# A change to a kernel

A Trainium2 kernel in raw Bass. Each change is traced through the code before it is run; then its result is given, and at the end why.

## The inputs

From the reference program:

~~~python
D_MODEL = 1024
BATCH = 1
SEQ = 256
DEPTH = 2
N_A_LAYERS = DEPTH // 2
N_B_LAYERS = DEPTH - N_A_LAYERS
N_DENSE = (DEPTH + 1) // 2
N_MOE = DEPTH // 2
RMS_EPS = 1e-6
A_HEADS = 4
A_INNER = D_MODEL
A_HEAD_DIM = A_INNER // A_HEADS
A_CONV = 4
A_CHUNK = 64
B_HEADS = 16
B_HEAD_DIM = D_MODEL // B_HEADS
B_KV_GROUPS = 4
B_REP = B_HEADS // B_KV_GROUPS
CMP_LEN = 32
CMP_STRIDE = 16
CMP_HIDDEN = 256
SEL_BLOCK = 64
SEL_TOPN = 16
WINDOW = 512
NSA_Q_BLOCK = 32
FORCED_SCORE = 1e4
FFN_DENSE = 2816
N_EXPERTS = 8
TOP_K = 2
FFN_EXPERT = 3584
FFN_TOKEN_BLOCK = 128
kernel_name = "yoco_mlstm_nsa_moe_block"
_drawn_inputs = setup_inputs
def setup_inputs(seed: int = 0) -> dict:
    key = jax.random.key(seed)
    ks = jax.random.split(key, 24)
    f32 = jnp.float32
    def nrm(k, shape, s):
        return jax.random.normal(k, shape, f32) * s
    D = D_MODEL
    HD = B_HEADS * B_HEAD_DIM
    GD = B_KV_GROUPS * B_HEAD_DIM
    i_bias = nrm(ks[4], (N_A_LAYERS, A_HEADS), 0.1)
    f_bias = jnp.linspace(3.0, 6.0, A_HEADS, dtype=f32)[None, :] + nrm(ks[5], (N_A_LAYERS, A_HEADS), 0.1)
    return {
        "x": nrm(ks[0], (BATCH, SEQ, D), 1.0),
        "norm_mix": 1.0 + nrm(ks[1], (DEPTH, D), 0.02),
        "norm_ffn": 1.0 + nrm(ks[2], (DEPTH, D), 0.02),
        "a_w_in": nrm(ks[3], (N_A_LAYERS, D, 4 * A_INNER + 2 * A_HEADS), D ** -0.5),
        "a_b_gate": jnp.concatenate([i_bias, f_bias], axis=-1),
        "a_conv": nrm(ks[6], (N_A_LAYERS, A_CONV, 2 * A_INNER), A_CONV ** -0.5),
        "a_norm_h": 1.0 + nrm(ks[7], (N_A_LAYERS, A_INNER), 0.02),
        "a_w_out": nrm(ks[8], (N_A_LAYERS, A_INNER, D), A_INNER ** -0.5),
        "norm_kv": 1.0 + nrm(ks[9], (D,), 0.02),
        "b_w_kv": nrm(ks[10], (D, 6 * GD), D ** -0.5),
        "b_cmp_pos": nrm(ks[11], (CMP_LEN, 2, B_HEAD_DIM), 0.02),
        "b_cmp_w1": nrm(ks[12], (2, CMP_LEN * B_HEAD_DIM, CMP_HIDDEN), (CMP_LEN * B_HEAD_DIM) ** -0.5),
        "b_cmp_w2": nrm(ks[13], (2, CMP_HIDDEN, B_HEAD_DIM), CMP_HIDDEN ** -0.5),
        "b_w_q": nrm(ks[14], (N_B_LAYERS, D, HD + 3 * B_HEADS), D ** -0.5),
        "b_b_gate": nrm(ks[15], (N_B_LAYERS, 3 * B_HEADS), 0.02),
        "b_w_out": nrm(ks[16], (N_B_LAYERS, HD, D), HD ** -0.5),
        "f_w_gu": nrm(ks[17], (N_DENSE, D, 2 * FFN_DENSE), D ** -0.5),
        "f_w_down": nrm(ks[18], (N_DENSE, FFN_DENSE, D), FFN_DENSE ** -0.5),
        "m_router": nrm(ks[19], (N_MOE, D, N_EXPERTS), D ** -0.5),
        "m_w_gu": nrm(ks[20], (N_MOE, N_EXPERTS, D, 2 * FFN_EXPERT), D ** -0.5),
        "m_w_down": nrm(ks[21], (N_MOE, N_EXPERTS, FFN_EXPERT, D), FFN_EXPERT ** -0.5),
        "norm_final": 1.0 + nrm(ks[22], (D,), 0.02),
    }
def setup_inputs(seed=0):
    import zlib
    import numpy as np
    out = dict(_drawn_inputs(seed))
    spreads = {}
    factors = {'norm_kv': 2.724, 'b_cmp_pos': 3.321, 'b_b_gate': 5.025, 'norm_final': 2.824}
    for name, (base, spread) in spreads.items():
        noise = np.random.default_rng([zlib.crc32(name.encode()), seed]).standard_normal(out[name].shape)
        drawn = base * np.exp(spread * noise) if base else spread * noise
        out[name] = __import__('jax').numpy.asarray(drawn.astype(out[name].dtype))
    for name, factor in factors.items():
        out[name] = (out[name] * factor).astype(out[name].dtype)
    return out
~~~

## The kernel

This version passes the check below. Parts that the changes do not touch are left out, as marked.

~~~python
import concourse.bass as bass
from concourse import mybir
from contextlib import ExitStack
P = 128
D, T = 1024, 256
NT, KD = T // P, D // P
HA, DA = 4, 256
HB, DB, G, R = 16, 64, 4, 4
NC_, CL, CS = 15, 32, 16
CH = 256
FD, NE, FE = 2816, 8, 3584
EPS = 1e-6
# ... lines 13 to 15 left out
SLOT = 2048
RAW, SPLIT = 7, 4
UP_SLOTS, DOWN_SLOTS = 28, 14
JOB_SLOTS = UP_SLOTS + DOWN_SLOTS
PAIRS, PAIRS_MAX = NE // 2, NE // 2 + 4
CAP_B = 64
# ... lines 22 to 24 left out
AHEAD = 3
SC = 4
TURN = 4
C_GAIN = 0
C_CONV = C_GAIN + 56
# ... lines 30 to 35 left out
C_END = C_WS + KD * WS
def trunk(nc, x, packed, wts, moe, norm_ffn1, norm_final, out):
    F32, FR, I32 = mybir.dt.float32, mybir.dt.float32r, mybir.dt.int32
# ... lines 39 to 42 left out
    def sb(name, shape, dt=F32, at=None):
        size = 4
        for n in shape[1:]:
            size *= n
        if at is None:
            at = edge[0]
            edge[0] = (at + size + 31) // 32 * 32
        return nc.alloc_sbuf_tensor_at(name, list(shape), dt, offset=at), at
    raw, raw_at = sb("raw", [P, RAW, SLOT])
    w_hi, _ = sb("w_hi", [P, SPLIT, SLOT], FR)
    w_lo, _ = sb("w_lo", [P, RAW, SLOT], FR, raw_at)
    xs, _ = sb("xs", [P, NT, D])
    xn, xn_at = sb("xn", [P, NT, D])
    ht_hi, ht_at = sb("ht_hi", [P, KD, T], FR)
    ht_lo, _ = sb("ht_lo", [P, KD, T], FR)
    at_hi, a0 = sb("at_hi", [P, 22 * T], FR)
    at_lo, _ = sb("at_lo", [P, 22 * T], FR)
    arena_end = edge[0]
    sg, sg_at = sb("sg", [P, NT, 512])
    av, _ = sb("av", [P, NT, 512])
    pk, pk_at = sb("pk", [P, C_END])
# ... lines 64 to 70 stand in the diff
    rows, _ = sb("rows", [4, 8, T], F32, sg_at)
    o = a0
    qk, _ = sb("qk", [P, 16, T], F32, o); o += 16 * T * 4
    va, _ = sb("va", [P, NT, HA, DA + 1], F32, o); o += NT * HA * (DA + 1) * 4
    og, _ = sb("og", [P, NT, D], F32, o); o += NT * D * 4
    wd, _ = sb("wd", [P, HA, 384], F32, o); o += HA * 384 * 4
    pd, _ = sb("pd", [P, 2, 384], F32, o); o += 2 * 384 * 4
    nsel, _ = sb("nsel", [4, HA, P], F32, o); o += HA * P * 4
    assert o <= arena_end
    o = a0
    kt, _ = sb("kt", [P, 2, G, T], F32, o); o += 2 * G * T * 4
    vv, _ = sb("vv", [P, NT, 2, G * DB], F32, o); o += NT * 2 * G * DB * 4
    qt, _ = sb("qt", [P, 8, T], F32, o); o += 8 * T * 4
    ct_at = o
    ct, _ = sb("ct", [P, 2, G, T], F32, o); o += 2 * G * T * 4
    xf_at = o
    xf, _ = sb("xf", [P, XW], F32, o); o += (XW * 4 + 31) // 32 * 32
    hidt, _ = sb("hidt", [P, 2, 2, G * NC_], F32, o); o += 4 * G * NC_ * 4
    vbd, _ = sb("vbd", [P, G, R * DB], F32, o); o += G * R * DB * 4
    dat, _ = sb("dat", [P, NT, T], F32, o); o += NT * T * 4
    att, _ = sb("att", [P, 2, 2, 32], F32, o); o += 128 * 4
    gat, _ = sb("gat", [P, NT, 48], F32, o); o += 96 * 4
    coef, _ = sb("coef", [P, 2, 32], F32, o); o += 64 * 4
    assert o <= arena_end, (o, arena_end)
    xc_hi, _ = sb("xc_hi", [P, XW], FR, ct_at)
    xc_lo, _ = sb("xc_lo", [P, XW], FR, sg_at)
    hid, _ = sb("hid", [G * NC_, 2, CH], F32, small_at)
    sc, _ = sb("sc", [P, SC, 512], F32, xf_at)
    ptg = [sb("pt_even", [P, 4, R, P], F32, sg_at)[0], sb("pt_odd", [P, 4, R, P], F32, ct_at)[0]]
    pc, _ = sb("pc", [P, HB, 32], F32, small_at)
    hg_hi, _ = sb("hg_hi", [P, NT, D], FR, a0 + 28 * P * 4)
    hg_lo, _ = sb("hg_lo", [P, NT, D], FR, a0 + 22 * T * 4 + 28 * P * 4)
    junk, _ = sb("junk", [P, NT, D], F32, a0)
    pct, _ = sb("pct", [P, NT, 512], F32, xn_at)
# ... lines 105 to 110 stand in the diff
    cval, _ = sb("cval", [P, NT, NC_])
# ... lines 112 to 123 stand in the diff
    gatej, _ = sb("gatej", [P, NT, COLS])
    consts, _ = sb("consts", [P, 4])
    stats, _ = sb("stats", [P, 64])
    cmx, _ = sb("cmx", [P, 2, HB])
    kc, _ = sb("kc", [P, G, 48])
    big8, _ = sb("big8", [P, 2, NT * NE * NE], F32, dcb_at)
    lgt, _ = sb("lgt", [P, NT, P], F32, dcb_at)
# ... lines 131 to 139 stand in the diff
        return ctx.enter_context(nc.semaphore(name))
    landed = [sem(f"landed{i}") for i in range(RAW)]
    s_hi, s_lo, s_used, s_hh = sem("hi_ready"), sem("lo_ready"), sem("slot_used"), sem("half_hi_ready")
# ... lines 143 to 146 left out
    s_const = sem("constants_ready")
# ... lines 148 to 151 left out
    s_y, s_xu = sem("y_ready"), sem("x_updated")
# ... lines 153 to 161 left out
    s_g, s_silu, s_u, s_mul = sem("gate_half"), sem("silu_done"), sem("up_half"), sem("act_done")
# ... lines 163 to 177 left out
    s_lgt, s_lgc = sem("logits_turned"), sem("logits_copied")
    s_selm, s_rank, s_tab = sem("chosen"), sem("ranked"), sem("jobs_ready")
    s_sel, s_gs, s_sgc = sem("one_hot"), sem("places"), sem("places_copied")
# ... lines 181 to 197 stand in the diff
    def cmp_tile(i):
        return FIRST_T if i == 0 else 1 - FIRST_T
# ... lines 200 to 203 left out
    def tile_ready(engine, sem_, c, t, n):
        if t == 0:
            engine.wait_ge(sem_, c + 1)
        else:
            engine.wait_ge(s_used, n + 1)
    def up_slot(c, h, u, paired):
        return (3 if paired else 2) * (2 * c + h) + u
    def column(job):
        return slice(job, job + 1) if isinstance(job, int) else bass.ds(job, 1)
    def down_slot(d, paired):
        return 3 * d + 2 if paired else d
    def scatter_banks(late):
        return (6, 7, 5, 2) if late else (6, 7, 1, 5)
    block = ctx.enter_context(nc.Block())
    @block.sync
    def _(sp):
        def load(n, src, base=0, off=0):
            if base or n >= RAW:
                sp.wait_ge(s_used, off + n - RAW + 1)
            sp.dma_start(raw[:, n % RAW, :], src).then_inc(landed[n % RAW], 16)
        sp.dma_start(xs[:, 0, :], x[0, 0:P, :]).then_inc(s_x[0], 16)
# ... lines 225 to 264 left out
    def _(pool):
        n = [0]
        g = nc.gpsimd
        def step(ins):
            n[0] += 1
            ins.then_inc(s_pc, 1)
            pool.wait_ge(s_pc, n[0])
        step(g.memset(ident[:], 0.0))
        step(g.affine_select(out=ident[:], in_=ident[:], compare_op=ALU.not_equal, fill=1.0, base=0,
                             pattern=[[-1, P]], channel_multiplier=1))
# ... lines 275 to 279 left out
        step(g.affine_select(out=nsel[:], in_=nsel[:], compare_op=ALU.not_equal, fill=-1.0, base=0,
                             pattern=[[-1, HA], [0, P]], channel_multiplier=1))
        step(g.memset(tri_mask[:], 0.0))
        step(g.affine_select(out=tri_mask[:, 0:P], in_=tri_mask[:, 0:P], compare_op=ALU.is_ge, fill=NEG,
                             base=0, pattern=[[1, P]], channel_multiplier=-1))
# ... lines 285 to 299 left out
        for t in range(NT):
            step(g.iota(cval[:, t, :], [[CS, NC_]], base=CL - 1 - t * P, channel_multiplier=-1,
                        allow_small_or_imprecise_dtypes=True))
            step(g.affine_select(out=cval[:, t, :], in_=cval[:, t, :], compare_op=ALU.is_ge, fill=NEG,
                                 base=t * P - (CL - 1), pattern=[[-CS, NC_]], channel_multiplier=1))
# ... lines 305 to 307 left out
            step(g.affine_select(out=cval[:, t, :], in_=cval[:, t, :], compare_op=ALU.is_ge, fill=0.0,
                                 base=t * P - (CL - 1), pattern=[[-CS, NC_]], channel_multiplier=1))
        step(g.memset(tri1[:], 1.0))
        step(g.affine_select(out=tri1[:], in_=tri1[:], compare_op=ALU.is_gt, fill=0.0, base=0,
                             pattern=[[1, P]], channel_multiplier=-1))
        step(g.memset(tri8[:], 1.0))
        step(g.affine_select(out=tri8[:], in_=tri8[:], compare_op=ALU.is_gt, fill=0.0, base=0,
                             pattern=[[1, NE], [-1, NE]], channel_multiplier=0))
        step(g.iota(slot_iota[:], [[1, P]], base=0, channel_multiplier=0, allow_small_or_imprecise_dtypes=True))
        g.iota(iot[:], [[1, NE]], base=0, channel_multiplier=0, allow_small_or_imprecise_dtypes=True).then_inc(s_const, 1)
# ... lines 318 to 321 left out
        pool.wait_ge(s_xu, 8)
        for t in range(NT):
# ... lines 324 to 333 stand in the diff
        pool.wait_ge(s_hidt, 1)
        g.memset(pc[:], 0.0).then_inc(s_const, 1)
# ... lines 336 to 348 left out
    def _(act):
        a = nc.scalar.activation
        done = [0]
        def split_to(m):
            while done[0] <= min(m, N0 - 1 + TURN):
                n = done[0]
                act.wait_ge(landed[n % RAW], 16 * (n // RAW + 1))
                if n >= SPLIT:
                    act.wait_ge(s_used, n - SPLIT + 1)
                a(w_hi[:, n % SPLIT, :], raw[:, n % RAW, :], ACT.Copy).then_inc(s_hi, 1)
# ... lines 359 to 367 left out
        def square(i, t, updates=None, dst=xn):
# ... lines 369 to 373 left out
        def squares(i, updates=None, dst=xn):
            for t in range(NT):
                square(i, t, updates, dst)
        def tile_high(t, gain, base, banks, pairs=range(4)):
# ... lines 378 to 383 left out
        def ht_high(p, gain, base, dst=ht_hi, banks=(0, 1, 2, 3)):
# ... lines 385 to 585 left out
        def gained_high(t):
            act.wait_ge(s_hgx, t + 1)
            a(hg_hi[:, t, :], xn[:, t, :], ACT.Copy).then_inc(s_hgh, 1)
# ... lines 589 to 592 left out
        act.wait_ge(s_xu, 11)
        a(xn[:, 1, 0:512], xs[:, 1, 0:512], ACT.Square, accum_out=stats[:, 20:21]).then_inc(s_sqh, 1)
        act.wait_ge(s_xu, 12)
        a(xn[:, 1, 512:D], xs[:, 1, 512:D], ACT.Square, accum_out=stats[:, 13:14]).then_inc(s_sq, 1)
        tile_high(1, 6, 24, (4, 5, 2, 7), (2, 3))
        for t in range(NT):
            act.wait_ge(s_lgt, t + 1)
            a(lgt[0:2 * NE, t, :], B[3 * t][0:2 * NE, 0:P], ACT.Copy).then_inc(s_lgc, 1)
        act.wait_ge(s_le, 1)
        a(rt[:, 2, :], rt[:, 1, :], ACT.Exp).then_inc(s_lex, 1)
        split_to(N0 + 2)
        gained_high(1)
        split_to(N0 - 1 + TURN)
# ... lines 606 to 616 stand in the diff
            a(selt[:, k, :], B[6][:, 0:2 * P], ACT.Copy).then_inc(s_sgc, 1)
# ... lines 618 to 654 stand in the diff
                    split(last + AHEAD)
                    used(last)
                    act.wait_ge(s_mul, (i + up_plus) * 7 + (12 + c))
                    a(sg[:, 0, :], B[0][:, :], ACT.Silu).then_inc(s_silu, 1)
                    if c:
                        high_a(c - 1, up_plus)
# ... lines 661 to 712 stand in the diff
        act.wait_ge(s_tab, 1)
        rounds = act.value_load(tab[0:1, 0:1], min_val=PAIRS - 1, max_val=PAIRS_MAX - 1)
        def both_phases(i):
            phase(i, N0 + UP_SLOTS, 1, 0, 0, 3, i * 2 + 2)
            phase(i, N0 + UP_SLOTS + JOB_SLOTS, 0, 1, 1, 3, i * 2 + 3)
# ... lines 718 to 723 left out
        for n in range(4):
            t, half = divmod(n, 2)
            w = slice(half * 512, half * 512 + 512)
            act.wait_ge(s_xu, rounds * 8 + (17 + n))
# ... lines 728 to 730 left out
    def _(dve):
        v = nc.vector
        done, ch = [0], [0]
        def split_to(m):
            while done[0] <= min(m, N0 - 1 + TURN):
                n = done[0]
                dve.wait_ge(s_hi, n + 1)
                v.tensor_tensor(w_lo[:, n % RAW, :], raw[:, n % RAW, :], w_hi[:, n % SPLIT, :].bitcast(F32),
                                ALU.subtract).then_inc(s_lo, 1)
# ... lines 740 to 747 left out
        def step(ins):
            ch[0] += 1
            ins.then_inc(s_dc, 1)
            dve.wait_ge(s_dc, ch[0])
# ... lines 752 to 786 left out
        first = slice(0, SLOT // 2), slice(SLOT // 2, SLOT)
# ... lines 788 to 1100 left out
        def job_tables(part):
# ... lines 1102 to 1151 left out
            elif part == 9:
                spread(gatej, r[9], 1, NE - 1, early)
            elif part == 10:
                spread(gatej, r[9], NE, 4, late)
                step(v.tensor_tensor(r[6], r[6], cap.rearrange("p (o e) -> p o e", o=1).broadcast_to([P, NT, NE]),
                                     ALU.subtract))
# ... lines 1158 to 1188 stand in the diff
                dst = slice(4 * c * P, (4 * c + 4) * P)
                v.tensor_tensor(at_lo[:, dst], B[4 + c % 2][:, :], at_hi[:, dst].bitcast(F32), ALU.subtract).then_inc(s_tpl, 1)
            def product_a(c):
                dve.wait_ge(s_used, i * (2 * JOB_SLOTS) + (first + up_slot(c, 1, 1, paired) + 1))
# ... lines 1193 to 1224 stand in the diff
                    split(last + AHEAD)
                    if c:
# ... lines 1227 to 1247 stand in the diff
                if gather is not None:
                    if m == gather:
# ... lines 1250 to 1272 stand in the diff
                    dve.wait_ge(s_scat, i * 8 + (4 * down + n + 1))
                    dve.wait_ge(s_xu, i * 8 + (4 * down + 9 + n))
                    xv = xs[:, t, half * 512:(half + 1) * 512]
                    v.tensor_tensor(xv, xv, B[bank][:, :], ALU.add).then_inc(s_xu, 1)
                    if up is not None:
                        split(length - 1 + min(AHEAD + n, TURN))
# ... lines 1279 to 1300 left out
    def _(pe):
        mm = nc.tensor.matmul
        def mm3(out_, sh, sl, mh, ml, first, last):
            mm(out_, sh, mh, start=first, stop=False)
            mm(out_, sh, ml, start=False, stop=False)
            return mm(out_, sl, mh, start=False, stop=last)
# ... lines 1307 to 1339 left out
        def features(n, bank, fresh=None, hi=ht_hi, lo=ht_lo):
# ... lines 1341 to 1349 left out
        def wide(n, b, banks, kt0, nkt, first, last, sem_, hi=hth, lo=htl, fresh=None):
# ... lines 1351 to 1360 left out
        def down(n, banks, kt0, first, last, hi=hth, lo=htl, fresh=None):
# ... lines 1362 to 1373 left out
        def down_two(n, banks, kt0, first, last, turns, fresh=None):
# ... lines 1375 to 1393 left out
        def small_features(bank, fresh=None):
# ... lines 1395 to 1668 left out
        def logits(t, ks):
            for k in ks:
                fresh_tile(5, t, k)
                to = B[3 * t][0:2 * NE, 0:P]
# ... lines 1673 to 1687 left out
        mm(B[1][:, 2 * NE:4 * NE], ones[:], rt[:, 5, :], start=True, stop=True).then_inc(s_rank, 1)
        def gather(h, bank, job, first=False):
            pe.wait_ge(s_sel, job * 2 + 2)
# ... lines 1691 to 1699 left out
        def places(job):
            for t in range(NT):
                mm(B[6][:, 2 * P:2 * P + 1], sel_oh[:, t, :].bitcast(F32), gatej[:, t, column(job)], start=t == 0, stop=t == 1)
            for t in range(NT):
                ins = nc.tensor.transpose(B[6][:, t * P:(t + 1) * P], sel_oh[:, t, :].bitcast(F32), ident[:])
            ins.then_inc(s_gs, 1)
        def gather_t(h, bank, job):
            pe.wait_ge(s_gr, job * 2 + (h + 1))
# ... lines 1708 to 1762 stand in the diff
        for h in range(2):
            gather_t(h, B[4 + h], 0)
        pe.wait_ge(s_gates, 1)
        places(0)
        pe.wait_ge(s_gal, 1)
# ... lines 1768 to 1774 stand in the diff
            def turned(c, plus):
                pe.wait_ge(s_mul, (i + plus) * 7 + (12 + c + 1))
# ... lines 1777 to 1798 stand in the diff
                if up is not None:
                    if m == 1 and down is not None:
                        pe.wait_ge(s_xu, i * 8 + (4 * down + 11))
                    if m == 2 and down is not None:
                        pe.wait_ge(s_xu, i * 8 + (4 * down + 12))
# ... lines 1804 to 1810 stand in the diff
                    if h == 0 and c and up == 0:
# ... lines 1812 to 1825 stand in the diff
                    if m == gather_at + 2:
                        gather(0, B[7], gather_job)
                    if m == gather_at + 3:
                        pe.wait_ge(s_gr, gather_job * 2 + 1)
                        gather(1, B[7], gather_job)
                    if m == gather_at + 4:
# ... lines 1832 to 1850 stand in the diff
                return
# ... lines 1852 to 1869 stand in the diff
        def both_phases(i):
            phase(i, N0 + UP_SLOTS, 1, 0, 0, 3, i * 2 + 2, 0)
            phase(i, N0 + UP_SLOTS + JOB_SLOTS, 0, 1, 1, 3, i * 2 + 3, 1)
# ... lines 1873 to 1943 left out
~~~

## The check

Each version is built for the chip and then run in the instruction-level simulator with its race detector on. The run must end, and the outputs must be finite and agree with the reference within bounds. A version can fail by a data race, a semaphore race, a deadlock, NaN or inf, wrong values, a read of memory that it has not written, or a refusal by the build. The simulator fills memory that was never written with NaN and refuses most reads of bytes that still belong to an earlier tile.

## Change 1, to the kernel above

~~~diff
--- before.py
+++ after.py
@@ -64,7 +64,7 @@
     ws_hi, _ = sb("ws_hi", [P, KD, WS + NE], FR)
     ws_lo, _ = sb("ws_lo", [P, KD, WS], FR)
     ident, _ = sb("ident", [P, P])
-    tri_mask, tri_at = sb("tri_mask", [P, T])
+    tri_mask, _ = sb("tri_mask", [P, T])
     small, small_at = sb("small", [P, 512])
     sel_oh, _ = sb("sel_oh", [P, NT, P], FR)
     slot_iota, _ = sb("slot_iota", [P, P])
@@ -105,6 +105,7 @@
     rows_g, _ = sb("rows_g", [P, D], F32, xn_at)
     y_hi, _ = sb("y_hi", [P, D], FR, xn_at)
     y_lo, _ = sb("y_lo", [P, D], FR, xn_at + D * 4)
+    y_b, _ = sb("y_b", [P, 512], F32, xn_at)
     g1b, _ = sb("g1b", [P, D], F32, sg_at)
     gfb, _ = sb("gfb", [P, D], F32, ht_at)
     dcb, dcb_at = sb("dcb", [P, NT, HB, NC_])
@@ -112,12 +113,12 @@
     ones, _ = sb("ones", [P, P])
     tri1, _ = sb("tri1", [P, P])
     tri8, _ = sb("tri8", [P, NE, NE])
-    at_b, hk_at = sb("at_b", [P, 28 * P], FR)
-    selt, _ = sb("selt", [P, 2, 2 * P], FR)
+    hk_hi, hk_at = sb("hk_hi", [P, KD, T], FR)
+    hk_lo, _ = sb("hk_lo", [P, KD, T], FR)
+    at_b, _ = sb("at_b", [P, 28, CAP_B], F32, hk_at)
+    selt, _ = sb("selt", [P, 2, 2 * P], FR, hk_at + 28 * CAP_B * 4)
     gcol, _ = sb("gcol", [P, 2])
-    hk_hi, _ = sb("hk_hi", [P, KD, T], FR, hk_at)
-    hk_lo, _ = sb("hk_lo", [P, KD, T], FR, hk_at + KD * T * 4)
-    assert KD * T * 8 <= (28 + 4) * P * 4
+    xb, _ = sb("xb", [P, KD, CAP_B], F32, ht_at + 4 * T * 4)
     iot, _ = sb("iot", [P, NE])
     tab, _ = sb("tab", [1, 32], I32)
     posj, _ = sb("posj", [P, NT, COLS])
@@ -131,9 +132,8 @@
     rt, _ = sb("rt", [P, 16, NT * NE])
     picks, _ = sb("picks", [P, 12, NE], F32, dcb_at)
     pwork, _ = sb("pwork", [P, NT, 8, NE], F32, dcb_at + 12 * NE * 4)
-    sgt, _ = sb("sgt", [P, 2, 4 * CAP_B], F32, pk_at)
-    avt, _ = sb("avt", [P, 2, 4 * CAP_B], F32, pk_at + 8 * CAP_B * 4)
-    fold, _ = sb("fold", [P, CAP_B], F32, tri_at)
+    sgb, _ = sb("sgb", [P, 2, 256], F32, pk_at)
+    avb, _ = sb("avb", [P, 2, 256], F32, pk_at + 2 * 256 * 4)
     assert edge[0] <= nc.sbuf_usable_end, edge[0]
     B = [ctx.enter_context(nc.psum_tensor(f"bank{i}", [P, 512], F32)) for i in range(8)]
     def sem(name):
@@ -181,17 +181,37 @@
     s_ga, s_gr, s_gt = sem("gathered"), sem("gathered_copied"), sem("gathered_transposed")
     s_gah, s_gal = sem("gathered_hi"), sem("gathered_lo")
     s_gc, s_gates = sem("place_gates_copied"), sem("token_gates_ready")
-    s_bg, s_bu, s_bt = sem("b_gate_copied"), sem("b_up_copied"), sem("b_folded")
-    s_bsilu, s_bact, s_bhi, s_blo = sem("b_silu_done"), sem("b_act_done"), sem("b_at_hi_ready"), sem("b_at_lo_ready")
-    s_yh, s_yl, s_scat, s_fin = sem("y_hi_ready"), sem("y_lo_ready"), sem("scattered"), sem("final_ready")
+    s_gb, s_bsilu, s_bact = sem("b_gathered"), sem("b_silu_done"), sem("b_act_done")
+    s_bt, s_bat = sem("b_act_transposed"), sem("b_at_ready")
+    s_yh, s_yl, s_yb, s_scat, s_fin = sem("y_hi_ready"), sem("y_lo_ready"), sem("b_y_ready"), sem("scattered"), sem("final_ready")
     QK0, V0, O0, WO0 = 0, 8, 12, 16
     FF0, DN0, KV0, W10, VV0, BO0, N0 = 20, 42, 53, 59, 65, 67, 71
     Q_SLOT = (57, 58, 63, 64)
     def job_slot(e, s):
         return moe[e, s, :, :].rearrange("e p n -> p (e n)")
+    def splits_before(n):
+        r, m = divmod(n - N0 - UP_SLOTS, 2 * JOB_SLOTS)
+        if r < 0:
+            return n
+        d = max(m - JOB_SLOTS, 0)
+        return N0 + UP_SLOTS + r * JOB_SLOTS + min(m, JOB_SLOTS) // 3 + 2 * (d // 3) + d % 3
+    def is_split(n):
+        return splits_before(n + 1) > splits_before(n)
+    def hi_order(n):
+        r = max((n - N0 - UP_SLOTS) // (2 * JOB_SLOTS), 0)
+        return splits_before(n) + r * (-JOB_SLOTS % SPLIT)
+    def hi_free(n):
+        p = n - 1
+        while not is_split(p) or hi_order(p) > hi_order(n) - SPLIT:
+            p -= 1
+        return p + 1
+    def hi_freed(i, n):
+        if isinstance(i, int):
+            return hi_free(n + i * (2 * JOB_SLOTS))
+        return i * (2 * JOB_SLOTS) + (hi_free(n + 4 * JOB_SLOTS) - 4 * JOB_SLOTS)
     def weights(buf, n, b):
-        ring = {id(raw): RAW, id(w_lo): RAW}.get(id(buf), SPLIT)
-        return buf[:, n % ring, :].rearrange("p (a b) -> p a b", b=b)
+        at = hi_order(n) % SPLIT if buf is w_hi else n % RAW
+        return buf[:, at, :].rearrange("p (a b) -> p a b", b=b)
     def head(n):
         t, g = ORDER[n // R]
         return t, R * g + n % R
@@ -324,10 +344,6 @@
             step(g.iota(dat[:, t, :], [[1, T]], base=-t * P, channel_multiplier=-1, allow_small_or_imprecise_dtypes=True))
             step(g.affine_select(out=dat[:, t, :], in_=dat[:, t, :], compare_op=ALU.is_ge, fill=NEG,
                                  base=t * P, pattern=[[-1, T]], channel_multiplier=1))
-        step(g.memset(fold[:], 0.0))
-        for first in (0, CAP_B):
-            step(g.affine_select(out=fold[:], in_=fold[:], compare_op=ALU.not_equal, fill=1.0, base=-first,
-                                 pattern=[[-1, CAP_B]], channel_multiplier=1))
         step(g.memset(xf[:, XW - 12:XW], 0.0))
         step(g.memset(kc[:], 0.0))
         g.memset(vbd[:], 0.0).then_inc(s_const, 1)
@@ -606,11 +622,13 @@
         def gathered_rows(h, bank, n):
             act.wait_ge(s_ga, n + h + 1)
             a(rows_g[:, h * 512:(h + 1) * 512], bank[:, :], ACT.Copy).then_inc(s_gr, 1)
-        def gathered_high(h, bank, n, kind):
-            first, width = (0, P) if kind == 0 else (4, CAP_B)
-            act.wait_ge(s_gt, n + h + 1)
-            a(ht_hi[:, first + 2 * h:first + 2 * h + 2, :].rearrange("p k (o t) -> p (k o) t", o=2)[:, :, 0:width],
-              bank[:, :].rearrange("p (k t) -> p k t", k=4)[:, :, 0:width], ACT.Copy).then_inc(s_gah, 1)
+        def gathered_high(h, bank, job):
+            act.wait_ge(s_gt, job * 2 + h + 1)
+            a(ht_hi[:, 2 * h:2 * h + 2, :].rearrange("p k (o t) -> p (k o) t", o=2),
+              bank[:, :].rearrange("p (k t) -> p k t", k=4), ACT.Copy).then_inc(s_gah, 1)
+        def gathered_b(h, bank, job):
+            act.wait_ge(s_gt, job * 2 + h + 1)
+            a(xb[:, 4 * h:4 * h + 4, :], bank[:, :].rearrange("p (k t) -> p k t", k=4)[:, :, 0:CAP_B], ACT.Copy).then_inc(s_gb, 1)
         def places_copied(job, k):
             act.wait_ge(s_gs, job + 1)
             a(gcol[:, k:k + 1], B[6][:, 2 * P:2 * P + 1], ACT.Copy).then_inc(s_gc, 1)
@@ -618,37 +636,38 @@
         for h in range(2):
             gathered_rows(h, B[h], 0)
         for h in range(2):
-            gathered_high(h, B[4 + h], 0, 0)
+            gathered_high(h, B[4 + h], 0)
         places_copied(0, 0)
         def phase(i, first, up, up_plus, down, gather, gather_job):
             paired = up is not None and down is not None
             length = (UP_SLOTS if up is not None else 0) + (DOWN_SLOTS if down is not None else 0)
             nxt = [TURN]
             def split(m):
-                while nxt[0] <= m and (up is not None or nxt[0] < length):
+                while nxt[0] <= m:
                     n = first + nxt[0]
-                    act.wait_ge(landed[n % RAW], i * (16 * 2 * JOB_SLOTS // RAW) + 16 * (n // RAW + 1))
-                    act.wait_ge(s_used, i * (2 * JOB_SLOTS) + (n - SPLIT + 1))
-                    a(w_hi[:, n % SPLIT, :], raw[:, n % RAW, :], ACT.Copy).then_inc(s_hi, 1)
+                    if is_split(n):
+                        act.wait_ge(landed[n % RAW], i * (16 * 2 * JOB_SLOTS // RAW) + 16 * (n // RAW + 1))
+                        act.wait_ge(s_used, hi_freed(i, n))
+                        a(w_hi[:, hi_order(n) % SPLIT, :], raw[:, n % RAW, :], ACT.Copy).then_inc(s_hi, 1)
                     nxt[0] += 1
             def used(m):
                 act.wait_ge(s_used, i * (2 * JOB_SLOTS) + (first + m + 1))
             def high_a(c, plus):
                 act.wait_ge(s_tp, (i + plus) * 7 + (11 + c + 1))
                 a(at_hi[:, 4 * c * P:(4 * c + 4) * P], B[4 + c % 2][:, :], ACT.Copy).then_inc(s_tph, 1)
-            def silu_b(c, plus):
-                act.wait_ge(s_bt, (i + plus) * 7 + (c + 1))
-                a(sgt[:, c % 2, :], B[4 + c % 2][:, 0:4 * CAP_B], ACT.Silu).then_inc(s_bsilu, 1)
-            def high_b(c, plus):
-                act.wait_ge(s_bact, (i + plus) * 7 + (c + 1))
-                a(at_b[:, 4 * c * P:(4 * c + 4) * P].rearrange("p (k t) -> p k t", k=4)[:, :, 0:CAP_B],
-                  avt[:, c % 2, :].rearrange("p (k t) -> p k t", k=4), ACT.Copy).then_inc(s_bhi, 1)
+            def silu_b(c):
+                if c >= 2:
+                    act.wait_ge(s_bact, i * 7 + (c - 1))
+                a(sgb[:, c % 2, :], B[0][:, 0:256], ACT.Silu).then_inc(s_bsilu, 1)
+            def turned_b(c):
+                act.wait_ge(s_bt, i * 7 + (c + 1))
+                src = B[4 + c % 2][:, 0:256].rearrange("p (b o t) -> p o b t", b=2, o=2)
+                a(at_b[:, 4 * c:4 * c + 4, :].rearrange("p (o b) t -> p o b t", o=2), src, ACT.Copy).then_inc(s_bat, 1)
             for m in range(DOWN_SLOTS):
                 c, h = divmod(m, 2)
                 if up is None:
-                    split(min(down_slot(m, paired) + AHEAD, length - 2))
                     if m == 0:
-                        high_b(6, 0)
+                        turned_b(6)
                     continue
                 last = up_slot(c, h, 1, paired)
                 if up == 0 and h == 0:
@@ -661,52 +680,41 @@
                 elif up == 0:
                     split(last + AHEAD)
                     if c == 0 and down == 1:
-                        high_b(6, 0)
+                        turned_b(6)
                 elif h == 0:
                     split(last + AHEAD)
+                    if c == 0:
+                        high_a(6, 0)
                     used(last)
-                    if c == 0:
-                        act.wait_ge(s_mul, i * 7 + (12 + 7))
-                    if c >= 2:
-                        act.wait_ge(s_bt, i * 7 + (c - 1))
-                    a(sg[:, c % 2, :], B[0][:, :], ACT.Copy).then_inc(s_bg, 1)
+                    silu_b(c)
                     if c:
-                        high_b(c - 1, 0)
-                    else:
-                        high_a(6, 0)
+                        turned_b(c - 1)
                 else:
                     split(last + AHEAD)
-                    used(last)
-                    a(av[:, c % 2, :], B[1][:, :], ACT.Copy).then_inc(s_bu, 1)
-                    if gather is not None and m == gather + 4:
-                        gathered_rows(1, B[7], gather_job * 2)
-                    if c < 6:
-                        split(last + AHEAD + 2)
-                        silu_b(c, 0)
                 if m == 3 and down is not None:
                     places_copied(i * 2 + (down + 1), up)
                 if gather is not None:
-                    if m == gather + 3 or (m == gather + 4 and up == 0):
+                    if m in (gather + 3, gather + 4):
                         gathered_rows(m - gather - 3, B[7], gather_job * 2)
                     if m in (gather + 5, gather + 7):
-                        gathered_high((m - gather - 5) // 2, B[7], gather_job * 2, 1 - up)
-            if up is None:
-                n = first + length - 1
-                act.wait_ge(landed[n % RAW], i * (16 * 2 * JOB_SLOTS // RAW) + 16 * (n // RAW + 1))
-                act.wait_ge(s_used, i * (2 * JOB_SLOTS) + (n - SPLIT + 1))
-                a(w_hi[:, n % SPLIT, 0:1024], raw[:, n % RAW, 0:1024], ACT.Copy).then_inc(s_hi, 1)
-            else:
+                        if up == 0:
+                            gathered_b((m - gather - 5) // 2, B[7], gather_job)
+                        else:
+                            gathered_high((m - gather - 5) // 2, B[7], gather_job)
+            if up is not None:
                 split(length - 1 + AHEAD)
             if down is not None:
                 act.wait_ge(s_gc, i * 2 + (down + 1))
-                for h in range(2):
-                    if h == 0:
-                        act.wait_ge(s_y, i * 2 + (9 + down + 1))
-                    else:
-                        used(length - 1)
-                    a(y_hi[:, h * 512:(h + 1) * 512], B[(0 if up is None else 2) + h][:, :], ACT.Copy, scale=gcol[:, down:down + 1]).then_inc(s_yh, 1)
-            if up == 1:
-                silu_b(6, 0)
+                if down == 0:
+                    for h in range(2):
+                        if h == 0:
+                            act.wait_ge(s_y, i + (9 + 1))
+                        else:
+                            used(length - 1)
+                        a(y_hi[:, h * 512:(h + 1) * 512], B[2 + h][:, :], ACT.Copy, scale=gcol[:, 0:1]).then_inc(s_yh, 1)
+                else:
+                    used(length - 1)
+                    a(y_b[:], B[0 if up is None else 2][:, :], ACT.Copy, scale=gcol[:, 1:2]).then_inc(s_yb, 1)
             if up is not None:
                 split(length - 1 + TURN)
         phase(0, N0, 0, 0, None, 3, 1)
@@ -1158,31 +1166,27 @@
             else:
                 spread(posj, r[6], NE, 4, late)
                 step(v.tensor_scalar(posj[:, :, late], posj[:, :, late], -1.0, None, ALU.add))
-        def gathered_low(h, bank, n, kind):
-            dve.wait_ge(s_gah, n + h + 1)
-            if kind == 0:
-                v.tensor_tensor(ht_lo[:, 2 * h:2 * h + 2, :].rearrange("p k t -> p (k t)"), bank[:, :],
-                                ht_hi[:, 2 * h:2 * h + 2, :].rearrange("p k t -> p (k t)").bitcast(F32),
-                                ALU.subtract).then_inc(s_gal, 1)
-            else:
-                both = ht_hi[:, 4 + 2 * h:6 + 2 * h, :].rearrange("p k (o t) -> p (k o) t", o=2)
-                v.tensor_tensor(both[:, :, CAP_B:P], bank[:, :].rearrange("p (k t) -> p k t", k=4)[:, :, CAP_B:P],
-                                both[:, :, 0:CAP_B].bitcast(F32), ALU.subtract).then_inc(s_gal, 1)
+        def gathered_low(h, bank, n):
+            dve.wait_ge(s_gah, n * 2 + (h + 1))
+            v.tensor_tensor(ht_lo[:, 2 * h:2 * h + 2, :].rearrange("p k t -> p (k t)"), bank[:, :],
+                            ht_hi[:, 2 * h:2 * h + 2, :].rearrange("p k t -> p (k t)").bitcast(F32),
+                            ALU.subtract).then_inc(s_gal, 1)
         for part in range(6):
             job_tables(part)
         for h in range(2):
-            gathered_low(h, B[4 + h], 0, 0)
+            gathered_low(h, B[4 + h], 0)
         split_to(N0 - 1 + TURN)
         def phase(i, first, up, up_plus, down, gather, gather_job):
             paired = up is not None and down is not None
             length = (UP_SLOTS if up is not None else 0) + (DOWN_SLOTS if down is not None else 0)
             nxt = [TURN]
             def split(m):
-                while nxt[0] <= m and (up is not None or nxt[0] < length):
+                while nxt[0] <= m:
                     n = first + nxt[0]
-                    dve.wait_ge(s_hi, i * (2 * JOB_SLOTS) + (n + 1))
-                    v.tensor_tensor(w_lo[:, n % RAW, :], raw[:, n % RAW, :], w_hi[:, n % SPLIT, :].bitcast(F32),
-                                    ALU.subtract).then_inc(s_lo, 1)
+                    if is_split(n):
+                        dve.wait_ge(s_hi, i * JOB_SLOTS + (splits_before(n) + 1))
+                        v.tensor_tensor(w_lo[:, n % RAW, :], raw[:, n % RAW, :], w_hi[:, hi_order(n) % SPLIT, :].bitcast(F32),
+                                        ALU.subtract).then_inc(s_lo, 1)
                     nxt[0] += 1
             def low_a(c, plus):
                 dve.wait_ge(s_tph, (i + plus) * 7 + (11 + c + 1))
@@ -1193,32 +1197,15 @@
                 dve.wait_ge(s_silu, (i + up_plus) * 7 + (12 + c + 1))
                 dve.wait_ge(s_tp, (i + up_plus) * 7 + (11 + c))
                 v.tensor_tensor(av[:, 0, :], sg[:, 0, :], B[1][:, :], ALU.mult).then_inc(s_mul, 1)
-            def product_b(c, plus):
-                dve.wait_ge(s_bsilu, (i + plus) * 7 + (c + 1))
+            def product_b(c):
+                dve.wait_ge(s_used, i * (2 * JOB_SLOTS) + (first + up_slot(c, 1, 1, paired) + 1))
+                dve.wait_ge(s_bsilu, i * 7 + (c + 1))
                 if c >= 2:
-                    dve.wait_ge(s_bhi, (i + plus) * 7 + (c - 1))
-                    dve.wait_ge(s_blo, (i + plus) * 7 + (c - 1))
-                v.tensor_tensor(avt[:, c % 2, :], sgt[:, c % 2, :], B[4 + c % 2][:, 4 * CAP_B:8 * CAP_B],
-                                ALU.mult).then_inc(s_bact, 1)
-            def low_b(c, plus):
-                dve.wait_ge(s_bact, (i + plus) * 7 + (c + 1))
-                dve.wait_ge(s_bhi, (i + plus) * 7 + (c + 1))
-                both = at_b[:, 4 * c * P:(4 * c + 4) * P].rearrange("p (k t) -> p k t", k=4)
-                v.tensor_tensor(both[:, :, CAP_B:P], avt[:, c % 2, :].rearrange("p (k t) -> p k t", k=4),
-                                both[:, :, 0:CAP_B].bitcast(F32), ALU.subtract).then_inc(s_blo, 1)
-            def updates(job, rows):
-                for n in rows:
-                    t, half = divmod(n, 2)
-                    dve.wait_ge(s_scat, job * 4 + (n + 1))
-                    dve.wait_ge(s_xu, job * 4 + (9 + n))
-                    xv = xs[:, t, half * 512:(half + 1) * 512]
-                    v.tensor_tensor(xv, xv, B[6 + half][:, :], ALU.add).then_inc(s_xu, 1)
+                    dve.wait_ge(s_bt, i * 7 + (c - 1))
+                v.tensor_tensor(avb[:, c % 2, :], sgb[:, c % 2, :], B[1][:, 0:256], ALU.mult).then_inc(s_bact, 1)
             for m in range(DOWN_SLOTS):
                 c, h = divmod(m, 2)
                 if up is None:
-                    split(min(down_slot(m, paired) + AHEAD, length - 2))
-                    if m == 0:
-                        low_b(6, 0)
                     continue
                 last = up_slot(c, h, 1, paired)
                 if up == 0 and h == 0:
@@ -1227,21 +1214,14 @@
                         low_a(c - 1, up_plus)
                 elif up == 0:
                     split(last + AHEAD)
-                    if c == 0 and down == 1:
-                        low_b(6, 0)
                     product_a(c)
                 elif h == 0:
-                    if c:
-                        split(last + 2)
-                        product_b(c - 1, 0)
                     split(last + AHEAD)
                     if c == 0:
                         low_a(6, 0)
                 else:
-                    split(last + 1)
-                    if c:
-                        low_b(c - 1, 0)
                     split(last + AHEAD)
+                    product_b(c)
                 if down is None and m < 3:
                     job_tables(6 + 2 * m)
                     job_tables(7 + 2 * m)
@@ -1250,23 +1230,17 @@
                         if down is not None:
                             dve.wait_ge(s_gs, i * 2 + (down + 2))
                         one_hot(column(gather_job), P if up else CAP_B)
-                    if m in (gather + 5, gather + 7):
-                        gathered_low((m - gather - 5) // 2, B[7], gather_job * 2, 1 - up)
-            if up is None:
-                n = first + length - 1
-                dve.wait_ge(s_hi, i * (2 * JOB_SLOTS) + (n + 1))
-                v.tensor_tensor(w_lo[:, n % RAW, 0:1024], raw[:, n % RAW, 0:1024], w_hi[:, n % SPLIT, 0:1024].bitcast(F32),
-                                ALU.subtract).then_inc(s_lo, 1)
-            else:
+                    if m in (gather + 5, gather + 7) and up == 1:
+                        gathered_low((m - gather - 5) // 2, B[7], i + 1)
+            if up is not None:
                 split(length - 1 + AHEAD)
             if down is not None:
-                dve.wait_ge(s_gc, i * 2 + (down + 1))
-                for h in range(2):
-                    dve.wait_ge(s_yh, i * 4 + (2 * down + h + 1))
-                    v.scalar_tensor_tensor(y_lo[:, h * 512:(h + 1) * 512], B[(0 if up is None else 2) + h][:, :], gcol[:, down:down + 1],
-                                           y_hi[:, h * 512:(h + 1) * 512].bitcast(F32), ALU.mult, ALU.subtract).then_inc(s_yl, 1)
-                if up == 1:
-                    product_b(6, 0)
+                if down == 0:
+                    dve.wait_ge(s_gc, i * 2 + 1)
+                    for h in range(2):
+                        dve.wait_ge(s_yh, i * 2 + (h + 1))
+                        v.scalar_tensor_tensor(y_lo[:, h * 512:(h + 1) * 512], B[2 + h][:, :], gcol[:, 0:1],
+                                               y_hi[:, h * 512:(h + 1) * 512].bitcast(F32), ALU.mult, ALU.subtract).then_inc(s_yl, 1)
                     split(length - 1 + TURN)
                 for n, bank in enumerate(scatter_banks(gather is None)):
                     t, half = divmod(n, 2)
@@ -1708,55 +1682,47 @@
             for k in range(4):
                 ins = nc.tensor.transpose(bank[:, k * P:(k + 1) * P], rows_g[:, (4 * h + k) * P:(4 * h + k + 1) * P], ident[:])
             ins.then_inc(s_gt, 1)
+        def wait_split(i, n):
+            pe.wait_ge(s_lo, i * JOB_SLOTS + (splits_before(n) + 1))
+        def wait_raw(i, n):
+            pe.wait_ge(landed[n % RAW], i * (16 * 2 * JOB_SLOTS // RAW) + 16 * (n // RAW + 1))
         def gu(i, n, s, bank, kind):
-            pe.wait_ge(s_lo, i * (2 * JOB_SLOTS) + (n + 1))
             half = s % 2
-            for k in range(4):
-                kk = 4 * half + k
-                block = slice((kk % 2) * P, (kk % 2) * P + P)
-                if kind == 0:
+            if kind == 0:
+                wait_split(i, n)
+                for k in range(4):
+                    kk = 4 * half + k
+                    block = slice((kk % 2) * P, (kk % 2) * P + P)
                     ins = mm3(bank[:, :], ht_hi[:, kk // 2, block], ht_lo[:, kk // 2, block], weights(w_hi, n, 512)[:, k, :],
                               weights(w_lo, n, 512)[:, k, :], kk == 0, kk == 7)
-                else:
-                    both = ht_hi[:, 4 + kk // 2, block]
-                    mm(bank[:, :], both, weights(w_hi, n, 512)[:, k, :], start=kk == 0, stop=False)
-                    ins = mm(bank[:, :], both, weights(w_lo, n, 512)[:, k, :], start=False, stop=kk == 7)
+            else:
+                wait_raw(i, n)
+                for k in range(4):
+                    kk = 4 * half + k
+                    for side in range(2):
+                        ins = mm(bank[64 * side:64 * side + 64, 0:256], xb[:, kk, :],
+                                 weights(raw, n, 512)[:, k, 256 * side:256 * side + 256], start=kk == 0, stop=kk == 7)
             ins.then_inc(s_used, 1)
         def down_part(i, n, d, kind, to=2):
-            pe.wait_ge(s_lo, i * (2 * JOB_SLOTS) + (n + 1))
             if kind == 0:
+                wait_split(i, n)
                 pe.wait_ge(s_tpl, i * 7 + (11 + d // 2 + 1))
+                for half in range(2):
+                    for k in range(2):
+                        kk = 2 * d + k
+                        block, w = slice(kk * P, (kk + 1) * P), slice(half * 512, half * 512 + 512)
+                        ins = mm3(B[to + half][:, :], at_hi[:, block], at_lo[:, block], weights(w_hi, n, 1024)[:, k, w],
+                                  weights(w_lo, n, 1024)[:, k, w], d == 0 and k == 0, d == 13 and k == 1)
+                    if d == 13 and half == 0:
+                        ins.then_inc(s_y, 1)
             else:
-                pe.wait_ge(s_blo, i * 7 + (d // 2 + 1))
-            for half in range(2):
+                wait_raw(i, n)
+                pe.wait_ge(s_bat, i * 7 + (d // 2 + 1))
                 for k in range(2):
-                    kk = 2 * d + k
-                    block, w = slice(kk * P, (kk + 1) * P), slice(half * 512, half * 512 + 512)
-                    first, last = d == 0 and k == 0, d == 13 and k == 1
-                    if kind == 0:
-                        ins = mm3(B[to + half][:, :], at_hi[:, block], at_lo[:, block], weights(w_hi, n, 1024)[:, k, w],
-                                  weights(w_lo, n, 1024)[:, k, w], first, last)
-                    else:
-                        mm(B[to + half][:, :], at_b[:, block], weights(w_hi, n, 1024)[:, k, w], start=first, stop=False)
-                        ins = mm(B[to + half][:, :], at_b[:, block], weights(w_lo, n, 1024)[:, k, w], start=False, stop=last)
-                if d == 13 and half == 0:
-                    ins.then_inc(s_y, 1)
-            ins.then_inc(s_used, 1)
-        def last_down(i, n):
-            pe.wait_ge(landed[n % RAW], i * (16 * 2 * JOB_SLOTS // RAW) + 16 * (n // RAW + 1))
-            pe.wait_ge(s_bact, i * 7 + 7)
-            for half in range(2):
-                mm(B[half][0:CAP_B, :], avt[:, 0, 3 * CAP_B:4 * CAP_B], raw[:, n % RAW, 1024 + half * 512:1536 + half * 512],
-                   start=False, stop=False)
-            pe.wait_ge(s_lo, i * (2 * JOB_SLOTS) + (n + 1))
-            pe.wait_ge(s_blo, i * 7 + 7)
-            block = slice(26 * P, 27 * P)
-            for half in range(2):
-                w = slice(half * 512, half * 512 + 512)
-                mm(B[half][:, :], at_b[:, block], weights(w_hi, n, 1024)[:, 0, w], start=False, stop=False)
-                ins = mm(B[half][:, :], at_b[:, block], weights(w_lo, n, 1024)[:, 0, w], start=False, stop=True)
-                if half == 0:
-                    ins.then_inc(s_y, 1)
+                    for side in range(2):
+                        ins = mm(B[to][64 * side:64 * side + 64, :], at_b[:, 2 * d + k, :],
+                                 weights(raw, n, 1024)[:, k, 512 * side:512 * side + 512],
+                                 start=d == 0 and k == 0, stop=d == 13 and k == 1)
             ins.then_inc(s_used, 1)
         for h in range(2):
             gather(h, B[h], 0, True)
@@ -1768,7 +1734,6 @@
         gu(0, N0, 0, B[0], 0)
         pe.wait_ge(s_gal, 2)
         gu(0, N0 + 1, 1, B[0], 0)
-        pe.wait_ge(s_const, 3)
         def phase(i, first, up, up_plus, down, gather_at, gather_job, following):
             paired = up is not None and down is not None
             length = (UP_SLOTS if up is not None else 0) + (DOWN_SLOTS if down is not None else 0)
@@ -1777,22 +1742,18 @@
                 if c >= 2:
                     pe.wait_ge(s_tpl, (i + plus) * 7 + (11 + c - 1))
                 elif down == 1:
-                    pe.wait_ge(s_bact, i * 7 + 7)
+                    pe.wait_ge(s_bat, i * 7 + 7)
                 for j in range(4):
                     ins = nc.tensor.transpose(B[4 + c % 2][:, j * P:(j + 1) * P], av[:, 0, j * P:(j + 1) * P], ident[:])
                 ins.then_inc(s_tp, 1)
-            def folded(c):
-                pe.wait_ge(s_bg, i * 7 + (c + 1))
-                pe.wait_ge(s_bu, i * 7 + (c + 1))
+            def turned_b(c):
+                pe.wait_ge(s_bact, i * 7 + (c + 1))
                 if c >= 2:
-                    pe.wait_ge(s_bact, i * 7 + (c - 1))
+                    pe.wait_ge(s_bat, i * 7 + (c - 1))
                 else:
                     pe.wait_ge(s_tpl, i * 7 + (11 + 7))
-                for half, src in enumerate((sg, av)):
-                    for j in range(4):
-                        to = (4 * half + j) * CAP_B
-                        ins = mm(B[4 + c % 2][:, to:to + CAP_B], src[:, c % 2, j * P:(j + 1) * P], fold[:],
-                                 start=True, stop=True)
+                for b in range(2):
+                    ins = nc.tensor.transpose(B[4 + c % 2][:, b * P:(b + 1) * P], avb[:, c % 2, b * P:(b + 1) * P], ident[:])
                 ins.then_inc(s_bt, 1)
             for m in range(DOWN_SLOTS):
                 c, h = divmod(m, 2)
@@ -1804,7 +1765,7 @@
                     if c and up == 0:
                         pe.wait_ge(s_mul if h else s_silu, (i + up_plus) * 7 + (12 + c))
                     elif c:
-                        pe.wait_ge(s_bu if h else s_bg, i * 7 + c)
+                        pe.wait_ge(s_bact if h else s_bsilu, i * 7 + c)
                     for u in range(2):
                         if m:
                             gu(i, first + up_slot(c, h, u, paired), 2 * m + u, B[h], up)
@@ -1812,14 +1773,14 @@
                         turned(c - 1, up_plus)
                     if m == 0 and up == 1:
                         turned(6, 0)
-                if up is None and m == DOWN_SLOTS - 1:
-                    last_down(i, first + down_slot(m, paired))
-                elif up is None and m >= 2:
+                    if h == 0 and c and up == 1:
+                        turned_b(c - 1)
+                if m == 0 and down == 1:
+                    turned_b(6)
+                if up is None and m >= 2:
                     down_part(i, first + down_slot(m, paired), m, down, 0)
                 elif paired:
                     down_part(i, first + down_slot(m, paired), m, down)
-                if h == 1 and up == 1:
-                    folded(c)
                 if m == 2 and paired:
                     places(i * 2 + (down + 1))
                 if gather_at is not None:
@@ -1832,19 +1793,22 @@
                         pe.wait_ge(s_gr, gather_job * 2 + 2)
                         gather_t(0, B[7], gather_job)
                     if m == gather_at + 6:
-                        pe.wait_ge(s_gal, gather_job * 2 + 1)
+                        if up == 0:
+                            pe.wait_ge(s_gb, (i + up_plus) * 2 + 1)
+                        else:
+                            pe.wait_ge(s_gal, (i + 1) * 2 + 1)
                         gather_t(1, B[7], gather_job)
             if following == "last":
-                pe.wait_ge(s_bg, i * 7 + 7)
-                pe.wait_ge(s_bu, i * 7 + 7)
+                pe.wait_ge(s_bsilu, i * 7 + 7)
                 for d in range(2):
                     down_part(i, first + length + down_slot(d, False), d, 1, 0)
             elif following is not None:
-                pe.wait_ge(s_gal, gather_job * 2 + 2)
                 if up == 0:
+                    pe.wait_ge(s_gb, (i + up_plus) * 2 + 2)
                     pe.wait_ge(s_silu, (i + up_plus) * 7 + (12 + 7))
                 else:
-                    pe.wait_ge(s_bg, i * 7 + 7)
+                    pe.wait_ge(s_gal, (i + 1) * 2 + 2)
+                    pe.wait_ge(s_bsilu, i * 7 + 7)
                 for u in range(2):
                     gu(i, first + length + u, u, B[0], following)
             if down is None:
@@ -1852,18 +1816,25 @@
             if up == 0:
                 pe.wait_ge(s_mul, (i + up_plus) * 7 + (12 + 7))
                 pe.wait_ge(s_tpl, (i + up_plus) * 7 + (11 + 6))
-            else:
-                pe.wait_ge(s_bact, i * 7 + 6)
+            elif up == 1:
+                pe.wait_ge(s_bact, i * 7 + 7)
+                pe.wait_ge(s_bat, i * 7 + 6)
             if up is None:
                 pe.wait_ge(s_xu, i * 8 + 16)
             if paired:
                 pe.wait_ge(s_sgc, i * 2 + (down + 2))
+            if down == 1:
+                pe.wait_ge(s_yb, i + 1)
             for n, b in enumerate(scatter_banks(gather_at is None)):
                 t, half = divmod(n, 2)
-                pe.wait_ge(s_yl, i * 4 + (2 * down + half + 1))
-                sel = selt[:, down, t * P:(t + 1) * P]
-                mm(B[b][:, :], sel, y_hi[:, half * 512:(half + 1) * 512], start=True, stop=False)
-                mm(B[b][:, :], sel, y_lo[:, half * 512:(half + 1) * 512], start=False, stop=True).then_inc(s_scat, 1)
+                if down == 0:
+                    pe.wait_ge(s_yl, i * 2 + (half + 1))
+                    sel = selt[:, 0, t * P:(t + 1) * P]
+                    mm(B[b][:, :], sel, y_hi[:, half * 512:(half + 1) * 512], start=True, stop=False)
+                    mm(B[b][:, :], sel, y_lo[:, half * 512:(half + 1) * 512], start=False, stop=True).then_inc(s_scat, 1)
+                else:
+                    own = slice(64 * half, 64 * half + 64)
+                    mm(B[b][:, :], selt[own, 1, t * P:(t + 1) * P].bitcast(F32), y_b[own, :], start=True, stop=True).then_inc(s_scat, 1)
         phase(0, N0, 0, 0, None, 3, 1, 1)
         pe.wait_ge(s_tab, 1)
         rounds = pe.value_load(tab[0:1, 0:1], min_val=PAIRS - 1, max_val=PAIRS_MAX - 1)
~~~

### Trace

1. The hunks, in order.
 - `tri_at` is dropped. `y_b` is added at `xn_at`.
 - `hk_hi`/`hk_lo` become owned tiles. `at_b` and `selt` alias them, and `xb` sits at `ht_at + 4*T*4`.
 - `sgb`/`avb` replace `sgt`/`avt` over `pk`. `fold` goes.
 - Semaphores `s_gb`, `s_bat`, `s_yb` are new and the B-fold semaphores go.
 - `splits_before`, `is_split`, `hi_order`, `hi_free`, `hi_freed` renumber the `w_hi` ring. `weights` follows them.
 - Pool loses the `fold` steps.
 - ACT: new `gathered_b`, `silu_b`, `turned_b`, a filtered `split`, and `y_b`.
 - DVE: the same filter, `product_b`, no `low_b`, and `y_lo` only for `down == 0`.
 - PE: `gu` and `down_part` of kind 1 read `raw` after `wait_raw`. `turned_b` transposes. `last_down` goes. The scatter for `down == 1` uses `selt[own]` and `y_b`.

2. Space and aliases. `at_b` is 28*64*4 = 7168 bytes and `selt` is 2*256*4 = 2048, so 9216 lies inside `hk_hi` plus `hk_lo`, 16384 bytes. The owned region was 28*128*4 + 2048 = 16384, so there is no growth. `xb` is 8*64*4 = 2048 bytes in `ht_hi[:, 4:6]`; A gathers write only `ht_hi[:, 0:4]`. `sgb`+`avb` are 4096 bytes over `pk`, the extent the removed tiles used. These close.

3. Ring numbers. N0 = 71 and N0+28 = 99 is round 0. In its first 42 slots `min(m, 42)//3` counts the slots with m%3 == 2, the A downs, 14 of them. In the next 42, `2*(d//3) + d%3` counts d%3 in {0,1}, the A ups, 28. The sum is 42, which agrees with `i * JOB_SLOTS` in the waits. `hi_order` adds 2 per round, so a round advances 44, which is 0 mod 4, and static ring positions hold for a register `i`. `RAW` = 7 divides 84, so landed counts of 12 loads per ring slot per round agree.

4. Is a `w_hi` place freed in time? For n = 101 in round 0, order 99, `hi_free` searches for order at most 95 and returns 96. The steady form, taken two rounds on, skips back to the split at m = 81 of the prior round and gives 97 when brought back. It is stricter and still refers to an earlier use, so neither overwrite nor cycle follows. Closed.

5. Operands of kind 1. `bank[64*side:64*side+64, 0:256]` takes M = 64 at column positions 0 and 64, each side in its own quadrants, so each side's `start` clears only its own bits, as the Trainium skill's PSUM page gives the zero region for trn2. Side 0 holds output columns 0:256 and side 1 holds 256:512. Transposing `avb` block b puts side o into columns o*64; the `"p (b o t) -> p o b t"` view writes block 2*o+b, which is feature order. The scatter contracts 64 rows from partition 0 or 64, with `selt` and `y_b` on the same partitions. Legal by shape. The old B scatter summed upper and lower row halves through one `selt`, so its rows must already be duplicated.

6. Buffer reuse in the B chain. `silu_b(c)` for c >= 2 waits `s_bact >= i*7 + c - 1`, the product that last read that half of `sgb`. `product_b(c)` waits `s_bt`, the transpose that last read `avb`. PE `turned_b(c)` waits `s_bat` at c-1 before reusing its bank. Bank 0 is rewritten by PE after `s_bsilu`, bank 1 after `s_bact`. `y_b` waits `used(length - 1)`, which lies after PE's earlier scatter and gathers; matmuls complete in program order by the Trainium skill's TensorE page. Closed.

7. Who writes `raw` while kind 1 reads it? `w_lo` is allocated at `raw_at`, so a split of slot n destroys `raw[:, n % 7]`. In an ordinary round only `is_split` slots are touched, and the B slots are not among them. For `both_phases` at the first phase's end, slots 141, 142 and 144 are A ups: the split is wanted and `gu` kind 0 waits `s_lo`. That case is sound.

8. The tail. PE's `following == "last"` branch runs in an `up == 1` phase and calls `down_part(i, first + length + down_slot(d, False), d, 1, 0)`. The call itself is left out, but the counters fix its place: after the rounds come B up with A down, then B downs alone, so first = 99 (modulo whole rounds), length = 42, and the next slots are 141, 142 as B downs. `is_split` depends only on n. For 141, m = 42 and `splits_before` goes 14 to 15: true. For 142, 15 to 16: true. For 144 also true. The helper has no case for this tail.

9. Does the up phase reach them? At m = 13, c = 6, h = 1, `last` = 3*13+1 = 40, so `split(last + AHEAD)` is `split(43)` and covers indices 42 and 43, slots 141 and 142. ACT fills `w_hi` and increments `s_hi`. DVE passes `s_hi` and issues `v.tensor_tensor(w_lo[:, n % RAW, :], raw[:, n % RAW, :], ...)`, writing ring slots 1 and 2. Later `split(length - 1 + TURN)` takes index 45: on ACT under `up is not None`, on DVE under `down == 0`, both of which hold here. Neither test looks at `gather` or at the following phase.

10. Does anything order PE's read against that write? PE waits `s_bsilu >= i*7 + 7`; ACT's `silu_b(6)` is issued at m = 12, before the m = 13 splits. Then `wait_raw` waits only the DMA landing, and `s_bat >= i*7 + 1` was met long before. No `s_lo` wait remains on kind 1. PE's wait on `s_bact >= i*7 + 7`, incremented by DVE after the two splits, stands after the `"last"` block, so it does not cover d = 0 and d = 1. In the other direction DVE waits only `s_hi`, and ACT only `landed` and an older `s_used`. The DVE write and PE read of `raw[:, 1]` and `raw[:, 2]` are unordered.

11. The values suffer too. If DVE comes first, PE multiplies by the small residual instead of the weight, for d = 0 and d = 1. For d = 3 (slot 144, ring 4) the split has the same effect, with its read in the final phase also guarded only by `landed` and `s_bat`. No deadlock follows, since those slots do land and DVE's waits are met.

12. Weighing. The renumbering and the B chain hold up for the repeated rounds. The tail splits slots that the new kind 1 path reads raw, and it does so whatever the number of rounds. The race detector should meet the unordered pair on `raw` before any output is compared; wrong values are the second possibility. The forecast is a data race.

Verdict before the run: it fails with a data race (chance of passing: 8 in 100).

### Result

The version read memory that it had not written, or went out of bounds.

~~~text
RuntimeError: Attempt to read data for sbuf tensor raw_49 (id: 6) accessed memory that's potentially conflicting with
  - w_lo_51 (line 50, 
~~~

## Trying a fix

Steps 8, 9 and 11 found this fault. The cut message's read is of `raw_49` and its conflict is `w_lo_51`: slots 141, 142 and 144 are split in the tail, then read raw. ACT and DVE must both stop at `length` there.

~~~diff
--- before.py
+++ after.py
@@ -644,5 +644,5 @@
             nxt = [TURN]
             def split(m):
-                while nxt[0] <= m:
+                while nxt[0] <= m and (gather is not None or nxt[0] < length):
                     n = first + nxt[0]
                     if is_split(n):
@@ -1182,5 +1182,5 @@
             nxt = [TURN]
             def split(m):
-                while nxt[0] <= m:
+                while nxt[0] <= m and (gather is not None or nxt[0] < length):
                     n = first + nxt[0]
                     if is_split(n):
~~~

With the bound, the tail stops at offset 41, so offsets 42, 43 and 45 keep their loaded weights, while phases with a gather still split ahead. Both engines drop the same three slots, so `s_hi` and `s_lo` stay matched, and the raw path waits on neither. The bound assumes that the left-out tail call likely passes `gather` as None, as `scatter_banks(gather is None)` suggests. A second fault in the new B chain may still show, but a pass is more likely. Chance of passing: 82 in 100.

The patched version passed the check.

The run confirms the repair: with both loops stopped at `length`, the check passes; the patched version was not run on a chip. The patch cures the fault, since the tail's raw weights are no longer overwritten. It gives up only splits that no kind 1 product reads and adds no wait. That the tail passes `gather` as None was a guess at the left-out call, and the pass bears it out. Neither hunk was tested alone.

## Why change 1 failed

The rule comes from the check's statement: most reads through one tensor name are refused while the bytes belong to another. Before the change, every down slot of the tail but the last was read as `w_hi` and `w_lo` after a wait on `s_lo`. `last_down` read `raw` only in columns from 1024 on, and the last split touched only `0:1024`.

The two caps belong together: with ACT's alone, DVE would wait for `s_hi` counts that never come.

A chip would be harmed too, by the code: PE could multiply by the low residual instead of the weight (not run on a chip).

The trace in hindsight. Step 12 went wrong: "The race detector should meet the unordered pair on `raw` before any output is compared". Step 11 even considered "If DVE comes first", but asked only about the values. The trace never applied the stated rule that most reads of bytes still belonging to an earlier tile are refused. At m = 13 DVE's splits depend on landings, older uses and ACT's `s_hi`, while PE reaches the tail downs only after its own m = 13 work. That made the write-first order plausible before the run.

The recounts in steps 3, 4 and 9 hold: 14 + 28 = 42 splits, waits of 96 and 97, last index 43, then 45. Slot 144 in step 11 is the same fault, and the patched version's cap removes it too.

To carry over. When some slots of a ring stop being converted in place, check the look-ahead loops of the last phase against the kind of slot that really follows there. If the converted and raw tensors alias, ask which is written last before the read, since the ownership check can refuse it before any race is reported.
